# A change to a kernel

A Trainium2 kernel in Tile for eight cores. Each change is traced through the code before it is run; then its result is given, and at the end why.

## The inputs

From the reference program:

~~~python
D_MODEL = 2048
BATCH = 1
SEQ = 1024
DEPTH = 1
CHUNK = 64
HEAD_DIM = 64
N_HEADS = 16
N_KV_HEADS = 2
GROUP = N_HEADS // N_KV_HEADS
ATTN_WIDTH = N_HEADS * HEAD_DIM
KV_WIDTH = N_KV_HEADS * HEAD_DIM
WINDOW = 128
WINDOW_CHUNKS = WINDOW // CHUNK
BAND = WINDOW_CHUNKS * CHUNK
N_BUCKETS = 32
MAX_DISTANCE = 128
CONV_WIDTH = D_MODEL // 2
CONV_K = 3
D_MIX = ATTN_WIDTH + CONV_WIDTH
SPLIT_SIZES = (ATTN_WIDTH, KV_WIDTH, KV_WIDTH, ATTN_WIDTH,
               CONV_WIDTH, CONV_WIDTH, CONV_WIDTH, CONV_WIDTH)
SPLIT_POINTS = tuple(int(s) for s in np.cumsum(SPLIT_SIZES)[:-1])
IN_COLS = int(sum(SPLIT_SIZES))
EPS = 1e-6
NEG = -1e30
kernel_name = "hymba_swa_sink_shortconv_t5bias"
_drawn_inputs = setup_float32
def setup_float32(seed: int = 0) -> dict:
    key = jax.random.key(0)
    ks = jax.random.split(key, 9)
    f32 = jnp.float32
    x = jax.random.normal(ks[0], (BATCH, SEQ, D_MODEL), f32)
    norm_w = 1.0 + 0.02 * jax.random.normal(ks[1], (DEPTH, D_MODEL), f32)
    w_in = jax.random.normal(ks[2], (DEPTH, D_MODEL, IN_COLS), f32) * D_MODEL ** -0.5
    sinks = jax.random.normal(ks[3], (DEPTH, N_HEADS), f32)
    conv_w = jax.random.normal(ks[4], (DEPTH, CONV_K, CONV_WIDTH), f32) * CONV_K ** -0.5
    conv_b = 0.01 * jax.random.normal(ks[5], (DEPTH, CONV_WIDTH), f32)
    w_out = jax.random.normal(ks[6], (DEPTH, D_MIX, D_MODEL), f32) * D_MIX ** -0.5
    rel_bias = 0.5 * jax.random.normal(ks[7], (N_BUCKETS, N_HEADS), f32)
    final_norm_w = 1.0 + 0.02 * jax.random.normal(ks[8], (D_MODEL,), f32)
    return {"x": x, "norm_w": norm_w, "w_in": w_in, "sinks": sinks,
            "conv_w": conv_w, "conv_b": conv_b, "w_out": w_out,
            "rel_bias": rel_bias, "final_norm_w": final_norm_w}
def setup_float32(seed=0):
    import zlib
    import numpy as np
    out = dict(_drawn_inputs(seed))
    spreads = {}
    factors = {'norm_w': 3.449, 'sinks': 64.0, 'conv_b': 61.587, 'final_norm_w': 8.186, 'rel_bias': 5.706}
    for name, (base, spread) in spreads.items():
        noise = np.random.default_rng([zlib.crc32(name.encode()), seed]).standard_normal(out[name].shape)
        drawn = base * np.exp(spread * noise) if base else spread * noise
        out[name] = __import__('jax').numpy.asarray(drawn.astype(out[name].dtype))
    for name, factor in factors.items():
        out[name] = (out[name] * factor).astype(out[name].dtype)
    return out
def setup_inputs():
    return {k: jnp.asarray(v).astype(jnp.bfloat16) for k, v in setup_float32(0).items()}
~~~

## The kernel

This version passes the check below.

~~~python
import math
import numpy as np
import concourse.bass as bass
import concourse.tile as tile
from concourse import mybir
from concourse.masks import make_identity
from concourse.libnrt import PhysicalAddress, get_dma_mask_from_physical, logical_to_physical_core_id
from concourse.kernels.custom_comms.operand import DstId, remote_transfer
BF = mybir.dt.bfloat16
F32 = mybir.dt.float32
ALU = mybir.AluOpType
ACTF = mybir.ActivationFunctionType
AX = mybir.AxisListType
D = 2048
KT = 16
HALO = 64
TOK = 512
EPS = 1e-6
NEG8 = -8e30
def input_shard_spec():
    q = ("core_b", "hbm")
    return {
        "w_out": (None, None, q),
        "sinks": (None, q),
        "conv_w": (None, None, q),
        "conv_b": (None, q),
        "rel_bias": (None, q),
        "final_norm_w": (q,),
    }
def _onehot():
    rel = np.arange(192) - 127
    n = -rel
    half, me = 16, 8
    ret = (n < 0).astype(np.int32) * half
    n = np.abs(n)
    nf = np.maximum(n, 1).astype(np.float32)
    large = me + (np.log(nf / me) / math.log(128 / me) * (half - me)).astype(np.int32)
    large = np.minimum(large, half - 1)
    b = ret + np.where(n < me, n, large).astype(np.int32)
    e = np.zeros((32, 192), np.float32)
    e[b, np.arange(192)] = 8.0
    return e
HALF_GROUP = 4
ENGINES = 16
def _routes(parity):
    phys = [logical_to_physical_core_id(lg, parity, trn_type="TRN2") for lg in range(128)]
    table = {}
    for lg, ps in enumerate(phys):
        chip = lg - lg % 8
        rank = lg % 8
        first = chip + rank - rank % 4
        taken, group = 0, []
        for r in range(first, first + 4):
            pd = phys[r]
            free = get_dma_mask_from_physical(ps, pd) & ~taken
            eng = [e for e in range(ENGINES) if free >> e & 1][:4]
            assert len(eng) == 4
            m = sum(1 << e for e in eng)
            taken |= m
            group.append((pd, m))
        root = phys[chip]
        table[ps] = (rank, group, (root, get_dma_mask_from_physical(ps, root)))
    return table
def kernel(tc, ins, outs):
    nc = tc.nc
    x, w_in = ins["x"], ins["w_in"]
    out = outs[0]
    ET = mybir.EngineType
    routes = [_routes(0), _routes(1)]
    with (
        tc.sbuf_pool(name="sb", bufs=1) as sb,
        tc.sbuf_pool(name="wk", bufs=2) as wk,
        tc.psum_pool(name="ps", bufs=1) as ps,
        tc.tile_pool(name="dr", bufs=1, space=bass.MemoryType.DRAM) as dr,
        tc.manual_schedule(engines={ET.PE, ET.SP, ET.DVE, ET.Activation, ET.Pool}),
    ):
        warm = sb.tile([128, 512], BF, name="warm")
        nc.vector.memset(warm[:], 0.0)
        wps = ps.tile([128, 512], F32, tag="b7", name="wps")
        for _ in range(9):
            nc.tensor.matmul(wps[:], warm[:, 0:128], warm[:], start=True, stop=True)
        params = sb.tile([24, 128], BF, name="params")
        nc.scalar.dma_start(out=params[0:16, :], in_=ins["norm_w"][0].rearrange("(a b) -> a b", a=16))
        nc.scalar.dma_start(out=params[16:22, :], in_=ins["conv_w"][0].rearrange("t (a b) -> (t a) b", a=2))
        nc.scalar.dma_start(out=params[22:24, :], in_=ins["conv_b"][0].rearrange("(a b) -> a b", a=2))
        ident = sb.tile([128, 128], BF, name="ident")
        make_identity(nc, ident[:])
        pid_sp = nc.sync.partition_id()
        half_sp, cq_sp = pid_sp // 4, pid_sp % 4
        pid_g = nc.gpsimd.partition_id()
        cq_g = pid_g % 4
        pid_v = nc.vector.partition_id()
        half_v, cq_v = pid_v // 4, pid_v % 4
        xT = sb.tile([128, KT, HALO + TOK], BF, name="xT")
        Wkv = sb.tile([128, KT, 256], BF, tag="wA", name="Wkv")
        Wq = sb.tile([128, KT, 256], BF, tag="wB", name="Wq")
        Wg = sb.tile([128, KT, 2, 256], BF, tag="wC", name="Wg")
        Wc = sb.tile([128, KT, 3, 256], BF, name="Wc")
        wv = w_in[0].rearrange("(k p) c -> p k c", p=128)
        w5 = w_in[0][:, 1280:6400].rearrange("(k p) (s c) -> p k s c", p=128, s=5)
        csl = bass.ds(cq_sp * 256, 256)
        cslg = bass.ds(cq_g * 256, 256)
        ks = [(0, 1), (1, 2), (2, 4), (4, 8), (8, 12), (12, 16)]
        def load_x(k0, k1):
            nc.sync.dma_start_transpose(
                out=xT[:, k0:k1, HALO:], in_=x[0][bass.ds(half_sp * 512, 512), 128 * k0 : 128 * k1]
            )
        def load_kv(eng, k0, k1):
            eng.dma_start(out=Wkv[:, k0:k1, :], in_=wv[:, k0:k1, 1024:1280])
        load_kv(nc.scalar, 0, 4)
        relb = sb.tile([32, 4], BF, name="relb")
        nc.scalar.dma_start(out=relb[:], in_=ins["rel_bias"][:, :])
        eh = nc.inline_tensor(_onehot(), name="t5_onehot")
        eh_sb = sb.tile([32, 192], F32, name="eh_sb")
        nc.scalar.dma_start(out=eh_sb[:], in_=eh[:, :])
        sink = sb.tile([128, 2], BF, name="sink")
        def load_g(eng, k0, k1, cs):
            if k1 - k0 == 1:
                eng.dma_start(out=Wg[:, k0, :, :], in_=w5[:, k0, 0:5:4, cs])
            else:
                for s in range(2):
                    eng.dma_start(out=Wg[:, k0:k1, s, :], in_=w5[:, k0:k1, 4 * s, cs])
        for k0, k1 in ks[:3]:
            load_g(nc.gpsimd, k0, k1, cslg)
        identf = sb.tile([128, 128], F32, name="identf")
        make_identity(nc, identf[:])
        for h in range(2):
            src = ins["sinks"][0].rearrange("(p h) -> h p", h=2)[h : h + 1, :]
            nc.gpsimd.dma_start(out=sink[64 * h : 64 * h + 64, :], in_=src.to_broadcast([64, 2]))
        ones = sb.tile([128, 2], F32, name="ones")
        nc.vector.memset(ones[:], 1.0)
        mhalf = sb.tile([128, 8], F32, name="mhalf")
        nc.vector.memset(mhalf[:], -0.5)
        epsb = sb.tile([128, 1], F32, name="epsb")
        nc.vector.memset(epsb[:], EPS)
        flags = sb.tile([128, 4], F32, name="flags")
        nc.vector.memset(flags[:, 0:1], 0.0)
        nc.vector.memset(flags[:, 1:2], 1.0)
        nc.vector.memset(flags[:, 2:3], NEG8)
        nc.vector.memset(flags[:, 3:4], 0.0)
        keep = sb.tile([128, 1], F32, name="keep")
        nc.vector.tensor_copy(keep[:], flags[:, bass.ds(half_v, 1)])
        negm = sb.tile([128, 1], F32, name="negm")
        nc.vector.tensor_copy(negm[:], flags[:, bass.ds(half_v + 2, 1)])
        pT_ps = ps.tile([128, 24], BF, tag="b7", name="pT_ps")
        nc.tensor.transpose(pT_ps[:], params[:], ident[0:24, 0:24])
        pT = sb.tile([128, 24], F32, name="pT")
        nc.vector.tensor_copy(pT[:], pT_ps[:])
        def load_group(k0, k1):
            load_x(k0, k1)
            nc.sync.dma_start(out=Wq[:, k0:k1, :], in_=wv[:, k0:k1, csl])
            if k0 >= 4:
                load_kv(nc.sync, k0, k1)
                load_g(nc.sync, k0, k1, csl)
        for k0, k1 in ks[:4]:
            load_group(k0, k1)
        relf = sb.tile([32, 4], F32, name="relf")
        t_sb = sb.tile([4, 192], BF, name="t_sb")
        xs0 = sb.tile([128, 2, HALO + TOK], BF, name="xs0")
        xs = [xs0[:, k] if k < 2 else xT[:, k] for k in range(KT)]
        acc = sb.tile([128, HALO + TOK], F32, name="acc")
        wkv = sb.tile([128, KT, 2, 64], BF, name="wkv")
        P1 = [ps.tile([128, TOK], F32, tag=f"b{i}", name=f"p1_{i}") for i in range(7)]
        def lhs1(i, k):
            if i == 0:
                return wkv[:, k, :, :].rearrange("p a b -> p (a b)")
            j = (i - 1) % 2
            if i < 3:
                return Wq[:, k, 128 * j : 128 * j + 128]
            return Wg[:, k, (i - 3) // 2, 128 * j : 128 * j + 128]
        def mm1(i, k):
            nc.tensor.matmul(P1[i][:], lhs1(i, k), xs[k][:, HALO:], start=(k == 0), stop=(k == KT - 1))
        sqs = {}
        def square(k):
            sq = wk.tile([128, TOK], F32, tag="w0", name="sq")
            nc.scalar.activation(sq[:], xT[:, k, HALO:], ACTF.Square)
            sqs[k] = sq
        def scale(k):
            nc.vector.tensor_scalar(xs[k][:, HALO:], xT[:, k, HALO:], pT[:, k : k + 1], None, op0=ALU.mult)
        def accum(k):
            if k == 0:
                nc.vector.tensor_copy(acc[:, HALO:], sqs[k][:])
            else:
                nc.vector.tensor_add(acc[:, HALO:], acc[:, HALO:], sqs[k][:])
        def halo():
            sqh = sb.tile([128, KT, HALO], F32, name="sqh")
            nc.scalar.activation(sqh[:], xT[:, :, 0:HALO], ACTF.Square)
            nc.vector.tensor_tensor(
                xs0[:, :, 0:HALO], xT[:, 0:2, 0:HALO], pT[:, 0:2].unsqueeze(2).to_broadcast([128, 2, HALO]), op=ALU.mult
            )
            nc.vector.tensor_tensor(
                xT[:, 2:, 0:HALO], xT[:, 2:, 0:HALO], pT[:, 2:KT].unsqueeze(2).to_broadcast([128, KT - 2, HALO]), op=ALU.mult
            )
            nc.vector.tensor_reduce(acc[:, 0:HALO], sqh[:].rearrange("p k t -> p t k"), axis=AX.X, op=ALU.add)
        scr = dr.tile([4, 64, 192], BF, name="scr")
        bias = sb.tile([128, 2, 2, 128], BF, name="bias")
        for k0, k1 in [(0, 4)] + ks[3:]:
            if k0 == 4:
                load_group(8, 12)
                nc.sync.dma_start_transpose(out=xT[:, :, 0:HALO], in_=x[0][bass.ds(half_sp * 448, 64), :])
                nc.sync.dma_start(out=scr[:], in_=t_sb[:].unsqueeze(1).to_broadcast([4, 64, 192]))
                load_group(12, 16)
                sf = scr[:].rearrange("h i u -> h (i u)")
                for p in range(2):
                    for h in range(2):
                        src = sf[2 * p + h : 2 * p + h + 1, 63 : 63 + 64 * 191].rearrange("o (i u) -> (o i) u", u=191)[:, 0:128]
                        nc.sync.dma_start(out=bias[64 * h : 64 * h + 64, 0, p, :], in_=src)
            if k0 == 12:
                halo()
            nc.vector.tensor_copy(
                wkv[:, k0:k1, :, :],
                Wkv[:, k0:k1, :].rearrange("p k (s h c) -> p k s h c", s=2, h=2)[:, :, :, bass.ds(cq_v // 2, 1), :].rearrange("p k s o c -> p k s (o c)"),
            )
            for k in range(k0, k1):
                square(k)
                scale(k)
                if k >= 1:
                    accum(k - 1)
                if k < 12:
                    for i in (1, 2, 0, 3, 4, 5, 6):
                        mm1(i, k)
                if k == 3:
                    nc.vector.tensor_copy(relf[:], relb[:])
                    t_ps = ps.tile([4, 192], F32, tag="b7", name="t_ps")
                    nc.tensor.matmul(t_ps[:], relf[:], eh_sb[:], start=True, stop=True)
                    nc.vector.tensor_copy(t_sb[:], t_ps[:])
        accum(KT - 1)
        def load_c(s, k0, k1):
            nc.sync.dma_start(out=Wc[:, k0:k1, s, :], in_=w5[:, k0:k1, 1 + s, csl])
        for s in range(3):
            for k0, k1 in ((0, 8), (8, 16)):
                load_c(s, k0, k1)
        wo = sb.tile([128, KT, 512], BF, name="wo")
        nc.sync.dma_start(out=wo[:], in_=ins["w_out"][0].rearrange("(k p) c -> p k c", p=128))
        xres = sb.tile([128, 4, 512], BF, name="xres")
        nc.sync.dma_start(
            out=xres[:],
            in_=x[0][bass.ds(half_sp * 512, 512), bass.ds(cq_sp * 512, 512)].rearrange("(t p) c -> p t c", p=128),
        )
        fw = sb.tile([128, 512], BF, name="fw")
        nc.sync.dma_start(out=fw[:], in_=ins["final_norm_w"].rearrange("(a b) -> a b", a=1).to_broadcast([128, 512]))
        st = ps.tile([128, 8], F32, tag="b7", name="st")
        blk = [HALO, HALO + 128, HALO + 256, HALO + 384, 0]
        for j, b in enumerate(blk):
            nc.tensor.matmul(st[:, j : j + 1], acc[:, b : b + 128], ones[:, 0:1], start=True, stop=True, skip_group_check=True)
        r = sb.tile([128, 5], F32, name="r")
        nc.vector.tensor_scalar(r[:], st[:, 0:5], 1.0 / D, EPS, op0=ALU.mult, op1=ALU.add)
        nc.gpsimd.tensor_tensor(r[:], r[:], mhalf[:, 0:5], op=ALU.pow)
        bias0 = sb.tile([128, 2, 2, 128], BF, name="bias0")
        nc.vector.tensor_copy(bias[:, 1, :, :], bias[:, 0, :, :])
        nc.vector.tensor_copy(bias0[:], bias[:])
        nc.vector.tensor_scalar(bias0[:, 0, :, 0:64], bias[:, 0, :, 0:64], negm[:], None, op0=ALU.add)
        sinkf = sb.tile([128, 2], F32, name="sinkf")
        nc.vector.tensor_copy(sinkf[:], sink[:])
        for i in (0, 1):
            for k in range(12, KT):
                mm1(i, k)
        RB = sb.tile([128, HALO + TOK], F32, name="RB")
        RBp = ps.tile([128, TOK], F32, tag="b7", name="RBp")
        for j in range(4):
            nc.tensor.matmul(RBp[:, 128 * j : 128 * j + 128], r[:, j : j + 1].to_broadcast([128, 128]), identf[:], start=True, stop=True, skip_group_check=True)
        nc.scalar.copy(RB[:, HALO:], RBp[:])
        for k in range(12, KT):
            mm1(2, k)
        hb = ps.tile([128, 2, HALO], F32, tag="b7", name="hb")
        nc.tensor.matmul(hb[:, 0, :], r[:, 4:5].to_broadcast([128, 128]), identf[:, 0:HALO], start=True, stop=True, skip_group_check=True)
        for k in range(KT):
            nc.tensor.matmul(hb[:, 1, :], lhs1(0, k), xs[k][:, 0:HALO], start=(k == 0), stop=(k == KT - 1), skip_group_check=True)
        nc.scalar.copy(RB[:, 0:HALO], hb[:, 0, :])
        for i in (3, 4, 5, 6):
            for k in range(12, KT):
                mm1(i, k)
        kvT = sb.tile([128, HALO + TOK], BF, name="kvT")
        kT2 = sb.tile([128, HALO + TOK], BF, name="kT2")
        nc.vector.tensor_mul(kvT[:, HALO:], P1[0][:], RB[:, HALO:])
        qT = []
        for p in range(2):
            t = sb.tile([128, TOK], BF, name=f"qT{p}")
            nc.vector.tensor_mul(t[:], P1[1 + p][:], RB[:, HALO:])
            qT.append(t)
        nc.vector.tensor_mul(kvT[:, 0:HALO], hb[:, 1, :], RB[:, 0:HALO])
        nc.scalar.copy(kT2[64:128, :], kvT[0:64, :])
        sg = [sb.tile([128, TOK], BF, name=f"sg{i}") for i in range(4)]
        def silu(i):
            gs = wk.tile([128, TOK], F32, tag=f"gs{i % 2}", name="gs")
            nc.vector.tensor_mul(gs[:], P1[3 + i][:], RB[:, HALO:])
            nc.scalar.activation(sg[i][:], gs[:], ACTF.Silu)
        RB2 = sb.tile([128, HALO + TOK], F32, name="RB2")
        nc.gpsimd.tensor_mul(RB2[:], RB[:], RB[:])
        gv = Wg[:].rearrange("p (t r a) s c -> p t r (a s c)", t=2, r=8)
        yv = [
            Wkv[:].rearrange("p (r a) c -> p r (a c)", r=8),
            Wq[:].rearrange("p (r a) c -> p r (a c)", r=8),
            gv[:, 0],
            gv[:, 1],
        ]
        yss = sb.tile([128, 4, 8, 2], BF, name="yss")
        nc.gpsimd.memset(yss[:], 0.0)
        ysend = sb.tile([128, 4, 512], BF, name="ysend")
        ssend = sb.tile([128, 4, 2], BF, name="ssend")
        v_sb = sb.tile([128, 8, 64], BF, name="v_sb")
        PT = sb.tile([128, 16, 128], BF, name="PT")
        sst = {}
        def scores(s, bank):
            S = ps.tile([128, 2, 2, 128], F32, tag=bank, name="S")
            bt = bias0 if s == 0 else bias
            nc.tensor.matmul(S[:], ident[:], bt[:], start=True, stop=False, skip_group_check=True)
            for c in range(2):
                n = 2 * s + c
                for p in range(2):
                    for h in range(2):
                        r_ = slice(64 * h, 64 * h + 64)
                        kt = kvT if h == 0 else kT2
                        nc.tensor.matmul(
                            S[r_, c, p, :], qT[p][r_, 64 * n : 64 * n + 64], kt[r_, 64 * n : 64 * n + 128],
                            start=False, stop=True, skip_group_check=True,
                        )
            sst[s] = S
        def smax(s):
            S = sst[s]
            mx = wk.tile([128, 2, 2], F32, name="mx")
            nc.vector.tensor_reduce(mx[:], S[:], axis=AX.X, op=ALU.max)
            mm = wk.tile([128, 2, 2], F32, name="mm")
            nc.vector.scalar_tensor_tensor(
                mm[:], mx[:], 0.125, sinkf[:].unsqueeze(1).to_broadcast([128, 2, 2]), op0=ALU.mult, op1=ALU.max
            )
            nm = wk.tile([128, 2, 2], F32, name="nm")
            nc.vector.tensor_scalar(nm[:], mm[:], -1.0, None, op0=ALU.mult)
            sd = wk.tile([128, 2, 2], F32, name="sd")
            nc.vector.tensor_tensor(sd[:], sinkf[:].unsqueeze(1).to_broadcast([128, 2, 2]), mm[:], op=ALU.subtract)
            es = sb.tile([128, 2, 2], F32, name=f"es{s}")
            den = sb.tile([128, 2, 2], F32, name=f"den{s}")
            E = wk.tile([128, 2, 2, 128], F32, tag="w0" if s < 2 else "w2", name="E")
            for c in range(2):
                for p in range(2):
                    nc.scalar.activation(
                        E[:, c, p, :], S[:, c, p, :], ACTF.Exp, scale=0.125,
                        bias=nm[:, c, p : p + 1], accum_out=den[:, c, p : p + 1],
                    )
            nc.scalar.activation(es[:], sd[:], ACTF.Exp)
            sst[s] = (E, den, es)
        def snorm(s):
            E, den, es = sst[s]
            nc.vector.tensor_add(den[:], den[:], es[:])
            nc.vector.reciprocal(den[:], den[:])
            Pn = wk.tile([128, 2, 2, 128], BF, name="Pn")
            nc.gpsimd.tensor_tensor(Pn[:], E[:], den[:].unsqueeze(3).to_broadcast([128, 2, 2, 128]), op=ALU.mult)
            sst[s] = Pn
        def transp(s, bank):
            pt_ps = ps.tile([128, 4, 128], BF, tag=bank, name="pt_ps")
            for i in range(4):
                nc.tensor.transpose(pt_ps[:, i, :], sst[s][:, i // 2, i % 2, :], ident[:])
            nc.scalar.copy(PT[:, 4 * s : 4 * s + 4, :], pt_ps[:])
        m_at = [sb.tile([128, 2, 256], BF, name=f"m_at{t}") for t in range(2)]
        m_cA = sb.tile([128, 2, 256], BF, name="m_cA")
        m_cB = [sb.tile([128, 256], BF, name=f"m_cB{j}") for j in range(2)]
        r_at = [sb.tile([128, 4, 2, 256], BF, name=f"r_at{t}") for t in range(2)]
        r_cA = sb.tile([128, 4, 2, 256], BF, name="r_cA")
        r_cB = [sb.tile([128, 4, 256], BF, name=f"r_cB{j}") for j in range(2)]
        def values(t, bank):
            O = ps.tile([128, 2, 256], F32, tag=bank, name=f"O{t}")
            for n in range(4 * t, 4 * t + 4):
                for p in range(2):
                    for h in range(2):
                        nc.tensor.matmul(
                            O[64 * h : 64 * h + 64, p, 64 * n - 256 * t : 64 * n - 256 * t + 64], v_sb[:, n, :], PT[:, 2 * n + p, 64 * h : 64 * h + 64],
                            start=True, stop=True, skip_group_check=True,
                        )
            for p in range(2):
                nc.vector.tensor_mul(m_at[t][:, p, :], O[:, p, :], sg[p][:, 256 * t : 256 * t + 256])
        u = [sb.tile([128, 2 + TOK], F32, name=f"u{j}") for j in range(2)]
        class Conv:
            def __init__(self, part, j, dst):
                self.part, self.j, self.dst = part, j, dst
                self.t0 = HALO + 256 * part
                self.lo = self.t0 - 2 if part == 0 else self.t0
                self.nt = 258 if part == 0 else 256
            def mm(self, i):
                a, n = (self.t0, 256) if i == 2 else (self.lo, self.nt)
                t = ps.tile([128, 258], F32, tag=f"b{3 + i}", name="cps")
                for k in range(KT):
                    nc.tensor.matmul(t[:, 0:n], Wc[:, k, i, 128 * self.j : 128 * self.j + 128], xs[k][:, a : a + n], start=(k == 0), stop=(k == KT - 1))
                return t
            def h(self):
                hp = self.mm(0)
                self.hs = wk.tile([128, 258], F32, name="hs")
                nc.vector.tensor_mul(self.hs[:, 0 : self.nt], hp[:, 0 : self.nt], RB2[:, self.lo : self.lo + self.nt])
            def zpre(self):
                self.z = sb.tile([128, 256], F32, name=f"z{self.part}{self.j}")
                b0 = 256 * self.part
                nc.gpsimd.tensor_mul(self.z[:], RB[:, self.t0 : self.t0 + 256], sg[2 + self.j][:, b0 : b0 + 256])
            def c(self):
                j, b0 = self.j, 256 * self.part
                cp = self.mm(1)
                o = self.lo - HALO + 2
                nc.vector.tensor_mul(u[j][:, o : o + self.nt], self.hs[:, 0 : self.nt], cp[:, 0 : self.nt])
                if self.part == 0:
                    nc.vector.tensor_scalar(u[j][:, 0:2], u[j][:, 0:2], keep[:], None, op0=ALU.mult)
                cw = lambda t: pT[:, 16 + 2 * t + j : 17 + 2 * t + j]
                y = wk.tile([128, 256], F32, name="y")
                nc.scalar.activation(y[:], u[j][:, b0 : b0 + 256], ACTF.Identity, scale=cw(0), bias=pT[:, 22 + j : 23 + j])
                nc.vector.scalar_tensor_tensor(y[:], u[j][:, b0 + 1 : b0 + 257], cw(1), y[:], op0=ALU.mult, op1=ALU.add)
                nc.vector.scalar_tensor_tensor(y[:], u[j][:, b0 + 2 : b0 + 258], cw(2), y[:], op0=ALU.mult, op1=ALU.add)
                nc.vector.tensor_mul(self.z[:], y[:], self.z[:])
            def b(self):
                bp = self.mm(2)
                nc.vector.tensor_mul(self.dst, bp[:, 0:256], self.z[:])
        def lhs2(kk, T):
            t0 = 128 * T
            if kk < 8:
                return r_at[T // 2][:, kk // 2, kk % 2, t0 % 256 : t0 % 256 + 128]
            a, j = (kk - 8) % 4, (kk - 8) // 4
            if T < 2:
                return r_cA[:, a, j, t0 : t0 + 128]
            return r_cB[j][:, a, t0 - 256 : t0 - 128]
        def wrow(kk):
            if kk < 8:
                return kk
            return 8 + 2 * ((kk - 8) % 4) + (kk - 8) // 4
        def proj(T, c0, c1, bank):
            n = c1 - c0
            op = ps.tile([128, 512], F32, tag=bank, name=f"op{T}")
            for kk in range(KT):
                nc.tensor.matmul(op[:, 0:n], lhs2(kk, T), wo[:, wrow(kk), c0:c1], start=(kk == 0), stop=(kk == KT - 1))
            yf = wk.tile([128, 512], F32, tag="gs0", name="yf")
            nc.vector.tensor_add(yf[:, 0:n], op[:, 0:n], xres[:, T, c0:c1])
            junk = wk.tile([128, 512], F32, tag="w2", name="junk")
            ss = wk.tile([128, 1], F32, name="ss")
            nc.scalar.activation(junk[:, 0:n], yf[:, 0:n], ACTF.Square, accum_out=ss[:])
            nc.vector.tensor_mul(ysend[:, T, c0:c1], yf[:, 0:n], fw[:, c0:c1])
            return ss
        def sums(T, ss):
            nc.vector.tensor_copy(ssend[:, T, 0:1], ss[:])
            nc.vector.tensor_tensor(ssend[:, T, 1:2], ss[:], ssend[:, T, 0:1], op=ALU.subtract)
        def final(T):
            tot = wk.tile([128, 2], F32, name="tot")
            nc.vector.tensor_reduce(tot[:], yss[:, T].rearrange("p (h a) o -> p h a o", h=2), axis=AX.XY, op=ALU.add)
            rs = wk.tile([128, 2], F32, name="rs")
            nc.scalar.activation(rs[:], tot[:], ACTF.Sqrt, scale=1.0 / D, bias=epsb[:])
            nc.vector.reciprocal(rs[:], rs[:])
            for h in range(2):
                o = yv[T][:, 4 * h : 4 * h + 4]
                nc.vector.tensor_scalar(o, o, rs[:, h : h + 1], None, op0=ALU.mult)
                nc.sync.dma_start(out=out[0][512 * h + 128 * T : 512 * h + 128 * T + 128, :].rearrange("p (a c) -> p a c", a=4), in_=o)
        with tc.collective(
            replica_groups=[list(range(8))],
            shared_outs=[r_at[0][:], r_at[1][:], r_cA[:], r_cB[0][:], r_cB[1][:], Wkv[:], Wq[:], Wg[:], yss[:]],
            sems=10,
        ) as cc:
            def group_send(pieces):
                for arm in tc.SwitchCoreId([ET.Pool], n=256):
                    rank, group, _ = routes[arm.node_id_4 & 1][arm.pa.phys]
                    for s, src, dst in pieces:
                        transfers = []
                        for pd, m in group:
                            pa = PhysicalAddress.from_phys(pd)
                            transfers.append(remote_transfer(
                                dst_ids=[DstId(rid=pa.rid, pnc=pa.pnc)], dma_engine_mask=m,
                                remote_sem=cc.sems[s].sem, src=src, dst=dst[:, rank % 4],
                            ))
                        cc.remote_dma_fused(transfers)
                for s, src, dst in pieces:
                    cc.wait_inc(cc.sems[s], ENGINES, acquire=[dst])
            def root_send(pieces):
                for arm in tc.SwitchCoreId([ET.Pool], n=256):
                    table = routes[arm.node_id_4 & 1]
                    rank, _, (pd, m) = table[arm.pa.phys]
                    pa = PhysicalAddress.from_phys(pd)
                    for s, src, dst in pieces:
                        eng = [1 << e for e in range(ENGINES) if m >> e & 1]
                        n = len(eng) // len(src)
                        cc.remote_dma_fused([
                            remote_transfer(
                                dst_ids=[DstId(rid=pa.rid, pnc=pa.pnc)], dma_engine_mask=sum(eng[n * i : n * i + n]),
                                remote_sem=cc.sems[s].sem, src=a, dst=b[:, rank],
                            )
                            for i, (a, b) in enumerate(zip(src, dst))
                        ])
                        if rank == 0:
                            got = sum(bin(v[2][1]).count("1") for v in table.values() if v[2][0] == pd)
                            cc.wait_inc(cc.sems[s], got, acquire=dst)
            A0, A1 = Conv(0, 0, m_cA[:, 0, :]), Conv(0, 1, m_cA[:, 1, :])
            B0, B1 = Conv(1, 0, m_cB[0][:]), Conv(1, 1, m_cB[1][:])
            silu(0)
            scores(0, "b7")
            smax(0)
            silu(1)
            scores(1, "b0")
            silu(2)
            smax(1)
            scores(2, "b1")
            silu(3)
            for cv in (A0, A1, B0, B1):
                cv.zpre()
            smax(2)
            scores(3, "b2")
            snorm(0)
            A0.h()
            snorm(1)
            smax(3)
            A0.c()
            snorm(2)
            A0.b()
            vt_ps = ps.tile([128, 8, 128], BF, tag="b6", name="vt_ps")
            for n in range(8):
                nc.tensor.transpose(vt_ps[:, n, :], kvT[:, 64 * n : 64 * n + 128], ident[:])
            nc.scalar.copy(v_sb[:], vt_ps[:, :, 64:128])
            transp(0, "b7")
            transp(1, "b0")
            snorm(3)
            A1.h()
            values(0, "b6")
            A1.c()
            A1.b()
            transp(2, "b1")
            transp(3, "b2")
            B0.h()
            values(1, "b7")
            B0.c()
            B0.b()
            group_send([(0, m_at[0][:], r_at[0][:]), (1, m_cA[:], r_cA[:]), (9, m_at[1][:], r_at[1][:]), (2, m_cB[0][:], r_cB[0][:])])
            sums(0, proj(0, 0, 512, "b0"))
            root_send([(4, [ysend[:, 0], ssend[:, 0]], [yv[0], yss[:, 0]])])
            B1.h()
            B1.c()
            B1.b()
            group_send([(3, m_cB[1][:], r_cB[1][:])])
            final(0)
            sums(1, proj(1, 0, 512, "b1"))
            root_send([(5, [ysend[:, 1], ssend[:, 1]], [yv[1], yss[:, 1]])])
            sums(2, proj(2, 0, 512, "b2"))
            root_send([(6, [ysend[:, 2], ssend[:, 2]], [yv[2], yss[:, 2]])])
            final(1)
            sa = proj(3, 0, 256, "b6")
            sb_ = proj(3, 256, 512, "b7")
            nc.vector.tensor_add(sb_[:], sa[:], sb_[:])
            sums(3, sb_)
            root_send([(7, [ysend[:, 3, 0:256]], [yv[3][:, :, 0:256]]), (8, [ysend[:, 3, 256:512], ssend[:, 3]], [yv[3][:, :, 256:512], yss[:, 3]])])
            final(2)
            final(3)
~~~

## The check

Each version is built for the chip and then run in the instruction-level simulator with its race detector on. The run must end, and the outputs must be finite and agree with the reference within bounds. A version can fail by a data race, a semaphore race, a deadlock, NaN or inf, wrong values, a read of memory that it has not written, or a refusal by the build. The simulator fills memory that was never written with NaN and refuses most reads of bytes that still belong to an earlier tile. Tile gives a tile its slot at its first write; tiles of one tag take their slots in the order in which the code first writes them, while other ready work may be reordered; a deadlock over slots is found when the kernel is built.

## Change 1, to the kernel above

~~~diff
--- before.py
+++ after.py
@@ -77,8 +77,10 @@
         warm = sb.tile([128, 512], BF, name="warm")
         nc.vector.memset(warm[:], 0.0)
         wps = ps.tile([128, 512], F32, tag="b7", name="wps")
-        for _ in range(9):
+        for _ in range(6):
             nc.tensor.matmul(wps[:], warm[:, 0:128], warm[:], start=True, stop=True)
+        tabs = sb.tile([128, 2], F32, name="tabs")
+        nc.vector.memset(tabs[:], 1.0)
         params = sb.tile([24, 128], BF, name="params")
         nc.scalar.dma_start(out=params[0:16, :], in_=ins["norm_w"][0].rearrange("(a b) -> a b", a=16))
         nc.scalar.dma_start(out=params[16:22, :], in_=ins["conv_w"][0].rearrange("t (a b) -> (t a) b", a=2))
@@ -107,7 +109,9 @@
             )
         def load_kv(eng, k0, k1):
             eng.dma_start(out=Wkv[:, k0:k1, :], in_=wv[:, k0:k1, 1024:1280])
-        load_kv(nc.scalar, 0, 4)
+        load_kv(nc.scalar, 0, 2)
+        nc.scalar.activation(tabs[:, 1:2], tabs[:, 0:1], ACTF.Silu)
+        load_kv(nc.scalar, 2, 4)
         relb = sb.tile([32, 4], BF, name="relb")
         nc.scalar.dma_start(out=relb[:], in_=ins["rel_bias"][:, :])
         eh = nc.inline_tensor(_onehot(), name="t5_onehot")
@@ -146,6 +150,9 @@
         nc.tensor.transpose(pT_ps[:], params[:], ident[0:24, 0:24])
         pT = sb.tile([128, 24], F32, name="pT")
         nc.vector.tensor_copy(pT[:], pT_ps[:])
+        wps2 = ps.tile([128, 512], F32, tag="b6", name="wps2")
+        for _ in range(2):
+            nc.tensor.matmul(wps2[:], warm[:, 0:128], warm[:], start=True, stop=True)
         def load_group(k0, k1):
             load_x(k0, k1)
             nc.sync.dma_start(out=Wq[:, k0:k1, :], in_=wv[:, k0:k1, csl])
@@ -172,7 +179,7 @@
             nc.tensor.matmul(P1[i][:], lhs1(i, k), xs[k][:, HALO:], start=(k == 0), stop=(k == KT - 1))
         sqs = {}
         def square(k):
-            sq = wk.tile([128, TOK], F32, tag="w0", name="sq")
+            sq = wk.tile([128, TOK], F32, tag=f"w{k % 2}", name="sq")
             nc.scalar.activation(sq[:], xT[:, k, HALO:], ACTF.Square)
             sqs[k] = sq
         def scale(k):
@@ -194,7 +201,12 @@
             nc.vector.tensor_reduce(acc[:, 0:HALO], sqh[:].rearrange("p k t -> p t k"), axis=AX.X, op=ALU.add)
         scr = dr.tile([4, 64, 192], BF, name="scr")
         bias = sb.tile([128, 2, 2, 128], BF, name="bias")
-        for k0, k1 in [(0, 4)] + ks[3:]:
+        def pick_kv(k0, k1):
+            nc.vector.tensor_copy(
+                wkv[:, k0:k1, :, :],
+                Wkv[:, k0:k1, :].rearrange("p k (s h c) -> p k s h c", s=2, h=2)[:, :, :, bass.ds(cq_v // 2, 1), :].rearrange("p k s o c -> p k s (o c)"),
+            )
+        for k0, k1 in [(0, 2)] + ks[2:]:
             if k0 == 4:
                 load_group(8, 12)
                 nc.sync.dma_start_transpose(out=xT[:, :, 0:HALO], in_=x[0][bass.ds(half_sp * 448, 64), :])
@@ -207,23 +219,22 @@
                         nc.sync.dma_start(out=bias[64 * h : 64 * h + 64, 0, p, :], in_=src)
             if k0 == 12:
                 halo()
-            nc.vector.tensor_copy(
-                wkv[:, k0:k1, :, :],
-                Wkv[:, k0:k1, :].rearrange("p k (s h c) -> p k s h c", s=2, h=2)[:, :, :, bass.ds(cq_v // 2, 1), :].rearrange("p k s o c -> p k s (o c)"),
-            )
             for k in range(k0, k1):
                 square(k)
                 scale(k)
-                if k >= 1:
-                    accum(k - 1)
+                if k == k0:
+                    pick_kv(k0, k1)
+                if k >= 2:
+                    accum(k - 2)
                 if k < 12:
-                    for i in (1, 2, 0, 3, 4, 5, 6):
+                    for i in (1, 2, 3, 4, 5, 6, 0):
                         mm1(i, k)
                 if k == 3:
                     nc.vector.tensor_copy(relf[:], relb[:])
                     t_ps = ps.tile([4, 192], F32, tag="b7", name="t_ps")
                     nc.tensor.matmul(t_ps[:], relf[:], eh_sb[:], start=True, stop=True)
                     nc.vector.tensor_copy(t_sb[:], t_ps[:])
+        accum(KT - 2)
         accum(KT - 1)
         def load_c(s, k0, k1):
             nc.sync.dma_start(out=Wc[:, k0:k1, s, :], in_=w5[:, k0:k1, 1 + s, csl])
@@ -330,7 +341,7 @@
             nc.vector.tensor_tensor(sd[:], sinkf[:].unsqueeze(1).to_broadcast([128, 2, 2]), mm[:], op=ALU.subtract)
             es = sb.tile([128, 2, 2], F32, name=f"es{s}")
             den = sb.tile([128, 2, 2], F32, name=f"den{s}")
-            E = wk.tile([128, 2, 2, 128], F32, tag="w0" if s < 2 else "w2", name="E")
+            E = wk.tile([128, 2, 2, 128], F32, tag=f"w{s % 2}", name="E")
             for c in range(2):
                 for p in range(2):
                     nc.scalar.activation(
@@ -481,25 +492,25 @@
                             cc.wait_inc(cc.sems[s], got, acquire=dst)
             A0, A1 = Conv(0, 0, m_cA[:, 0, :]), Conv(0, 1, m_cA[:, 1, :])
             B0, B1 = Conv(1, 0, m_cB[0][:]), Conv(1, 1, m_cB[1][:])
-            silu(0)
+            for i in range(4):
+                silu(i)
+            for cv in (A0, A1, B0, B1):
+                cv.zpre()
             scores(0, "b7")
             smax(0)
-            silu(1)
             scores(1, "b0")
-            silu(2)
             smax(1)
             scores(2, "b1")
-            silu(3)
-            for cv in (A0, A1, B0, B1):
-                cv.zpre()
-            smax(2)
             scores(3, "b2")
             snorm(0)
+            smax(2)
             A0.h()
             snorm(1)
             smax(3)
+            nc.scalar.activation(tabs[:, 1:2], tabs[:, 0:1], ACTF.Sqrt)
+            snorm(2)
             A0.c()
-            snorm(2)
+            snorm(3)
             A0.b()
             vt_ps = ps.tile([128, 8, 128], BF, tag="b6", name="vt_ps")
             for n in range(8):
@@ -507,7 +518,6 @@
             nc.scalar.copy(v_sb[:], vt_ps[:, :, 64:128])
             transp(0, "b7")
             transp(1, "b0")
-            snorm(3)
             A1.h()
             values(0, "b6")
             A1.c()
~~~

### Trace

1. The diff, hunk by hunk.
 - Warm-up matmuls into `wps` (b7) go from 9 to 6. A new `tabs` [128, 2] F32 in `sb` is memset by VectorE.
 - `load_kv(nc.scalar, 0, 4)` is split into 0..2 and 2..4, with a ScalarE Silu on `tabs` between.
 - New `wps2` in b6 takes two matmuls, after the `pT` copy.
 - `sq` moves from tag w0 to w0/w1 by the parity of k.
 - The `wkv` copy becomes `pick_kv`; the groups become (0,2),(2,4),(4,8),(8,12),(12,16). It runs after `scale(k0)`.
 - `accum` lags by 2, `mm1` takes group 0 last, and a trailing `accum(KT - 2)` is added.
 - `E` moves to w0/w1 by s; `junk` alone keeps w2.
 - In the collective, the silus and zpre come first, smax and snorm move, a dummy Sqrt on `tabs` is added, and `snorm(3)` goes ahead of `transp(0)`.

2. `tabs`. `nc.vector.memset(tabs[:], 1.0)` writes both columns before the Silu reads column 0. Both activations write column 1, which no other line reads. Operands are SBUF F32 with the same form as the `Square` calls, legal on ScalarE. The two writes to column 1 are on one engine and tracked by tile history. Values are silu(1) and sqrt(1), both finite.

3. Activation tables. The Trainium skill's ScalarE page says that a function missing from the active set gives wrong values, but that a compiler pass puts a load before each activation that needs one. The dummy Sqrt is followed by Identity in `A0.c` and by copies; each real Exp, Silu, Square and Sqrt is its own activation for that pass. The dummies thus carry no value dependency.

4. `wps2` in b6. ps has bufs=1, so b6 goes wps2, P1[6], vt_ps, O0, then op3. `wps2` is written before the first `mm1(6, 0)`, and both are PE writes in program order. `mm1(6, 0)` has `start=(k == 0)`, so leftover bits and data in the bank are overwritten over the full 512 columns. Nobody reads `wps2`, just as nobody reads `wps`. Its input `warm` is memset at the top. No fault.

5. Space. w1 adds 2 x 2048 = 4096 bytes and `tabs` 32 after padding. The large `sb` tiles are xT 18432, Wkv and Wq 16384, Wg 16384, Wc 24576, wo 16384, received r_* 16384. With all the smaller `sb` tiles the pool totals about 167,200 bytes. wk holds w0, w1, w2, gs0, gs1 at 4096 each (20480), then Pn 2048, hs 2112, y 2048 and small ones of about 450. The sum is about 194,400 against roughly 208 KiB = 212,992. It fits with more than 5 KiB to spare.

6. `pick_kv` coverage. The groups cover k = 0..15 with no gap: `[(0, 2)] + ks[2:]`. Could `mm1(0, k)` read an unwritten `wkv[:, k]`? At k = 0 `pick_kv(0, 2)` precedes the mm1 loop; at k = 2 it is (2, 4); at k = 12 it is (12, 16), and the late mm1 calls come after. Wkv sources: ScalarE loads 0..2 and 2..4, `load_group` loads 4..8 from `ks[:4]`, then 8..12 and 12..16 at k0 == 4. Each range is loaded by a line before its pick.

7. k0 == 4 and k == 3. The DMA into `scr` reads `t_sb`, written at k == 3, now the end of group (2,4), still before group (4,8). SyncE may wait there with load_group(12, 16) behind it, but load_group(8, 12) is issued before. VectorE at k = 3 waits for `t_ps`, and PE reaches it after `mm1` of k = 3, needing scale(3) and pick(2,4), already ahead on VectorE. No cycle.

8. The sq slots. Even k use w0 and odd k use w1, two slots each, so square(k) reuses the slot of k-4. At k = 4 it needs accum(0), issued at k = 2. At k = 9 it needs accum(5), issued at k = 7. At k = 15 it needs accum(11), issued at k = 13. `scale(k)` waits on square(k) because both touch xT[:, k], but the needed accum is earlier on VectorE. The loop runs accum(0)..accum(13); the tail adds 14 and 15. Each term enters once, `k == 0` copies first, and `sqs` keeps the tile objects. `st` reads `acc` after all of them.

9. halo. At k0 == 12, `sqh` reads raw halo columns before the in-place VectorE scale. Its `acc[:, 0:HALO]` columns are disjoint from accum's. Moving the pick behind it changes no operand.

10. E slots. E0, E2 take the two w0 slots and E1, E3 the two w1 slots, after sq 12..15 are summed. No E waits for another E. `junk` alone uses w2.

11. Silus first. gs0 serves i = 0, 2 and gs1 serves i = 1, 3, two slots each, so none waits. P1[4..6] are read sooner, freeing b4, b5 and b6 for the conv and vt_ps. zpre reads sg[2], sg[3], now written just before. `RB2` is earlier on GpSimd.

12. Scores. S0..S3 use b7, b0, b1, b2, each formerly hb or P1[0..2], whose readers (kvT, qT, RB) come before the collective. Issuing scores(3) before smax(2) needs only its own bank b2. The mx/mm/nm/sd tags have two slots; s = 2 reuses those of s = 0, whose Exp is earlier on ScalarE.

13. Pn slots, the main question: does snorm(3) before transp(0) and transp(1) lock up? `Pn` has bufs=2. Pn2 needs Pn0 released by transp(0); Pn3 needs Pn1 released by transp(1). GpSimd therefore stops at Pn2 until PE does transp(0). PE's road there is A0.h, A0.c, A0.b, vt, transp(0), transp(1). Those matmuls write b3, b4, b5, b6, freed by VectorE silu reads, and read Wc, xs and kvT. None reads a GpSimd result that comes behind Pn1, and Pn0 and Pn1 come before Pn2.

14. The other engines on that road. VectorE's snorm(2) and snorm(3) do only add and reciprocal on `den`, without Pn. `A0.c` needs z, whose zpre is ahead of Pn0 on GpSimd, and y from ScalarE. `A0.h` needs RB2, also ahead. ScalarE has the exps of s = 2 and 3, Sqrt, Identity, then copies; none waits for Pn2. transp(0) takes b7 and transp(1) b0, whose last S readers are exps of s = 0 and 1, done earlier. So PE reaches both, then Pn2 and Pn3 proceed, and transp(2), transp(3) follow after A1.b. `group_send` is behind Pn3 on GpSimd, with no one needing it earlier. No cycle.

15. Python state: `sst[s]` passes S, then (E, den, es), then Pn in that order for every s. snorm(2) follows smax(2), and snorm(3) follows smax(3). transp reads `sst[s]` only afterwards.

16. Remote part: semaphores, `shared_outs`, waits and transfer sizes are untouched. Wkv's last local read is `pick_kv(12, 16)`, ahead of the collective. No new semaphore use arises.

17. Weighing. Values are the same sums and products in the same order; only issue order, tags and dummies differ. The riskiest new access is the Pn write of `snorm(3)`, ahead of the transposes that free its slot; it closes because PE's path to `transp(1, "b0")` needs nothing from GpSimd that comes behind Pn1. The forecast is a pass.

Verdict before the run: it passes the check (chance of passing: 90 in 100).

### Result

The version passed the check.

## Why change 1 passed

A near version read memory that it had not written, or went out of bounds:

~~~text
concourse.bass_interp.WorkerFailure: Worker process crashed during simulation: 1 (exit code 1), 2 (exit code 1), 3 (exit code 1), 4 (exit code 1), 5 (exit code 1), 6 (exit code 1), 7 (exit code 1), 8 (exit code 1)
Worker 1 raised RuntimeError: Attempt to read data for sbuf tensor wkv_194 (id: 30) accessed memory that's uninitialized
(The other workers' errors are in this exception's `raised`, and on stderr.)
~~~

From that version to this one:

~~~diff
--- before.py
+++ after.py
@@ -223,8 +223,6 @@
                 square(k)
                 scale(k)
-                if k == k0 and k > 0:
+                if k == k0:
                     pick_kv(k0, k1)
-                if k == 1:
-                    pick_kv(0, 2)
                 if k >= 2:
                     accum(k - 2)
~~~

The easiest place to break is the first trip of the group loop. With group 0 moved last, `mm1(0, 0)` reads `wkv[:, 0]` through `lhs1`, and `pick_kv` is the only writer of `wkv`. In this version `if k == k0:` holds at k = 0, so `pick_kv(0, 2)` is issued after `scale(0)` and before the `mm1` calls of k = 0. The later picks fall at k = 2, 4, 8 and 12, each ahead of the first matmul on its columns; for k = 12 to 15 those are the `mm1(0, k)` calls after the loop.

The near version had `if k == k0 and k > 0:` and ran `pick_kv(0, 2)` only `if k == 1:`. At k = 0 it therefore issued `mm1(0, 0)` with no write of `wkv[:, 0]` before it in the code. Tile takes a read's dependency from accesses traced earlier, so a later write cannot feed that read. All eight workers crashed, and the one error printed, worker 1's, ends with "sbuf tensor wkv_194 (id: 30) accessed memory that's uninitialized". The message names the tensor but not the instruction; in the near version's code `mm1(0, 0)` is the only read of `wkv` with no write of its columns before it. The rule comes from the code order and the message.

On a chip. No chip run of this version is shown, and a pass in the simulator leaves that open.

The trace in hindsight. The forecast was right. Step 6 decided it: it puts `pick_kv(0, 2)` before the mm1 loop at k = 0, exactly what the near version lost. The result settles the slot doubts of steps 8, 13 and 14. Step 5 holds: the printed shapes, padded to 32 bytes, give 167,232 bytes for `sb` and 194,368 with `wk`, about 18 KiB under the roughly 208 KiB. The order in step 15 matches the code. Step 8's "`scale(k)` waits on square(k)" holds only from k = 2, because `scale(0)` and `scale(1)` only read `xT` and write `xs0`; its slot argument starts at k = 4 and stands. Step 9 is wrong that the change moves the pick behind the halo: the kernel before it already issued the `wkv` copy after `halo()`, and the pick moved behind `scale(k0)`. Step 16 is wrong that `pick_kv(12, 16)` is the last local read of `Wkv`: `final(0)` reads the same bytes through `yv[0]`; it is only the last read of the loaded weights. Step 3 rests on the compiler placing the table loads, which no printed line shows.

To carry over. When a change moves a producer inside an unrolled loop whose trips also consume its result, check at the first trip of each group that the producing call is issued before the first consumer.
